# A change to a kernel

A Trainium2 kernel in raw Bass. Each change is traced through the code before it is run; then its result is given, and at the end why.

## The inputs

From the reference program:

~~~python
D_MODEL = 1024
BATCH = 1
SEQ = 256
DEPTH = 2
GRID_W = 64
CTX_LEN = 256
NA_HEADS = 8
NA_HEAD_DIM = 64
NA_WIN_ROWS = 8
NA_WIN_COLS = 16
NA_RPB_ROWS = 2 * NA_WIN_ROWS - 1
NA_RPB_COLS = 2 * NA_WIN_COLS - 1
GQA_HEADS = 8
GQA_KV_HEADS = 2
GQA_HEAD_DIM = 64
Q_BLOCK = 128
ROPE_THETA = 10000.0
HY_WIDTH = 512
HY_SHORT = 3
HY_FILTER_BANDS = 8
HY_FILTER_EMB = 1 + 2 * HY_FILTER_BANDS
HY_FILTER_HIDDEN = 64
HY_FAST_DECAY = 0.3
HY_SLOW_DECAY = 1.5
HY_DECAY_TARGET = 1e-2
PEER_HEADS = 8
PEER_NKEYS = 128
PEER_EXPERTS = PEER_NKEYS * PEER_NKEYS
PEER_DKEY = 256
PEER_TOPK = 16
PEER_CHUNK = 128
N_BRANCHES = 3
NA_WIDTH = NA_HEADS * NA_HEAD_DIM
GQA_Q_WIDTH = GQA_HEADS * GQA_HEAD_DIM
GQA_KV_WIDTH = GQA_KV_HEADS * GQA_HEAD_DIM
IN_SPLITS = (NA_WIDTH, NA_WIDTH, NA_WIDTH, GQA_Q_WIDTH, GQA_KV_WIDTH, GQA_KV_WIDTH, 3 * HY_WIDTH, N_BRANCHES * D_MODEL)
IN_COLS = sum(IN_SPLITS)
ALPHA = (2 * DEPTH) ** 0.25
BETA = (8 * DEPTH) ** -0.25
LN_EPS = 1e-5
RMS_EPS = 1e-6
~~~

The reference program's inputs, by name, type and shape:

~~~text
x: float32 [1, 256, 1024]
c: float32 [1, 1024]
ctx: float32 [1, 256, 1024]
c_ctx: float32 [1024]
w_ada: float32 [2, 1024, 6144]
b_ada: float32 [2, 6144]
w_in: float32 [2, 1024, 6912]
na_rpb: float32 [2, 8, 15, 31]
gqa_q_gain: float32 [2, 64]
gqa_k_gain: float32 [2, 64]
hy_short_w: float32 [2, 3, 1536]
hy_short_b: float32 [2, 1536]
hy_f_w1: float32 [2, 17, 64]
hy_f_b1: float32 [2, 64]
hy_f_freq1: float32 [2, 64]
hy_f_w2: float32 [2, 64, 64]
hy_f_b2: float32 [2, 64]
hy_f_freq2: float32 [2, 64]
hy_f_w3: float32 [2, 64, 1024]
hy_f_b3: float32 [2, 1024]
hy_bias: float32 [2, 512]
w_br_a: float32 [2, 512, 1024]
w_br_b: float32 [2, 512, 1024]
w_br_c: float32 [2, 512, 1024]
w_out: float32 [2, 1024, 1024]
ln1_g: float32 [2, 1024]
ln1_b: float32 [2, 1024]
peer_w_q: float32 [2, 1024, 2048]
peer_sub_keys: float32 [2, 2, 128, 128]
peer_u: float32 [2, 16384, 1024]
peer_v: float32 [2, 16384, 1024]
ln2_g: float32 [2, 1024]
ln2_b: float32 [2, 1024]
~~~

## The kernel

This version passes the check below. Parts that the changes do not touch are left out, as marked.

~~~python
import math
from contextlib import ExitStack
import numpy as np
import concourse.bass as bass
from concourse import mybir
f32 = mybir.dt.float32
f32r = mybir.dt.float32r
u32 = mybir.dt.uint32
ALU = mybir.AluOpType
ACT = mybir.ActivationFunctionType
AX = mybir.AxisListType
P = 128
D = 1024
KT = D // P
DEPTH = 2
TX = 256
NT = 2 * TX // P
# ... lines 18 to 26 left out
PEER_H, NKEYS, TOPK = 8, 128, 16
HP = 2 * PEER_H
SLOTS = PEER_H * TOPK
EXPERTS = NKEYS * NKEYS
# ... lines 31 to 34 left out
BC = 512
SC = 256
# ... lines 37 to 44 left out
NB = 8
# ... lines 46 to 48 left out
        self.eng, self.sem, self.n = eng, sem, 0
# ... lines 50 to 53 left out
def program(nc, a, scratch, out):
    ctx = ExitStack()
    with ctx:
        def sb(name, shape, dt=f32):
            return ctx.enter_context(nc.sbuf_tensor(name, shape, dt))
        def sem(name):
            return ctx.enter_context(nc.semaphore(name))
        arena_at = (nc.sbuf_base + 31) // 32 * 32
        arena = sb("arena", [P, 200 * 256])
        def at(kib, *dims, dt=None):
            n = int(np.prod(dims))
            o = int(kib * 256)
            assert o + n <= 200 * 256
            v = arena[:, o:o + n]
            if dt is not None:
                v = v.bitcast(dt)
            if len(dims) > 1:
                names = "abcde"[:len(dims)]
                v = v.rearrange(f"p ({' '.join(names)}) -> p {' '.join(names)}", **dict(zip(names, dims)))
            return v
        def placed(name, kib, *dims, dt=f32r):
            return nc.alloc_sbuf_tensor_at(name, [P, *dims], dt, offset=arena_at + int(kib * 1024))
        ps = ctx.enter_context(nc.psum_tensor("ps", [P, 8, 512], f32))
# ... lines 77 to 82 left out
        iota16 = sb("iota16", [P, TOPK])
# ... lines 84 to 87 left out
        h_parts = [placed("mixer_h_high", 16, KT, NT * P), placed("mixer_h_low", 32, KT, NT * P)]
        h_whole = placed("mixer_h", 32, KT, NT * P, dt=f32)
        raw = at(48, 2, KT, SC)
        w_parts = [[placed(f"mixer_w_{part}{i}", 64 + 16 * i + 8 * n, KT * SC) for n, part in enumerate(("high", "low"))]
                   for i in range(2)]
        S = dict(placed=placed, h_parts=h_parts, h_whole=h_whole, raw=raw, w_parts=w_parts, nc=nc, a=a, scratch=scratch, out=out, sb=sb, sem=sem, at=at, ps=ps, x=x, ident=ident,
                 ones=ones, ones_but_first=ones_but_first, rope_cos=rope_cos, rope_sin=rope_sin,
                 iota16=iota16, eps_ln=eps_ln, csilu=csilu)
# ... lines 96 to 123 left out
                    stage(l, {**S, "sem": stage_sem, "own": own})
# ... lines 125 to 127 left out
def modulation_and_filter(l, S):
    nc, a, at, ps = S["nc"], S["a"], S["at"], S["ps"]
    def sem(name):
        return S["sem"](f"{name}_f{l}")
    NBLK = 6 * D // BC
    x, ident = S["x"], S["ident"]
    h_parts, hT, raw, w_parts = S["h_parts"], S["h_whole"], S["raw"], S["w_parts"]
# ... lines 135 to 158 left out
    high_ready, low_ready = sem("block_high_ready"), sem("block_low_ready")
    xt_ps, h_raw, h_high, h_low = sem("xt_ps"), sem("h_raw"), sem("h_high"), sem("h_low")
# ... lines 161 to 172 left out
    with nc.Block() as block:
# ... lines 174 to 199 left out
        def _(act):
# ... lines 201 to 222 left out
            mod = S["scratch"]["mod"][l]
            act.wait_ge(ada_added, 2 * D // BC)
            act.dma_start(mod[:, 0:2 * D], brow[0:2, 0:2 * D]).then_inc(first_stored, 16)
# ... lines 226 to 231 left out
            for i in range(2):
                act.activation(w_parts[i][0][:], raw[:, i].rearrange("p k n -> p (k n)"), ACT.Copy).then_inc(high_ready, 1)
            for k in range(KT):
                act.wait_ge(h_raw, k + 1)
                act.activation(h_parts[0][:, k, :], hT[:, k, :], ACT.Copy).then_inc(h_high, 1)
        @block.vector
        def _(dve):
            step = Steps(dve, dve_step)
            if l == 0:
                dve.wait_ge(sig_ready, 1)
                dve.tensor_tensor(csilu[:], cin, csig, ALU.mult).then_inc(silu_ready, 1)
            arg, turns = hid[0:HID, 0], hid[0:HID, 1]
            def add_bias(b):
                part = b * BC // D
                dve.wait_ge(ada_ready, b + 1)
                dve.scalar_tensor_tensor(out=brow[0:2, b * BC:(b + 1) * BC], in0=ps[0:2, b % 2, :],
                                         scalar=1.0 if part in (1, 4) else 0.0, in1=brow[0:2, b * BC:(b + 1) * BC],
                                         op0=ALU.add, op1=ALU.add).then_inc(ada_added, 1)
# ... lines 250 to 262 left out
            for i in range(4):
                dve.wait_ge(k_ps, i + 1)
                dve.tensor_tensor(kk[:, i], ps[:, 2 + i, :], dec[:, i // 2], ALU.mult).then_inc(k_ready, 1)
# ... lines 266 to 268 left out
            for n, m in enumerate(SPECTRA):
                dve.wait_ge(spec_ps, n + 1)
                dve.tensor_tensor(ksp[:, m], ps[:, 2 + n % 4, :], rnorm, ALU.mult).then_inc(spec_ready, 1)
# ... lines 272 to 336 left out
        last = pe.matmul(out, left(i, k), right(j, k), start=(n == 0), stop=(n == len(pairs) - 1))
# ... lines 338 to 347 left out
def mixer(l, S):
    nc, a, at, ps, x, ident = S["nc"], S["a"], S["at"], S["ps"], S["x"], S["ident"]
    def sem(name):
        return S["sem"](f"{name}_m{l}")
    need_ctx = l < DEPTH - 1
    NS = 2 if need_ctx else 1
    NQ = NS * TX
    NQT = NQ // P
    placed = lambda name, kib, *dims, **kw: S["placed"](f"{name}_m{l}", kib, *dims, **kw)
    h_parts, raw, w_parts = S["h_parts"], S["raw"], S["w_parts"]
# ... lines 358 to 383 left out
    conv_in = at(196, 2, NQ)
    sg = at(192, 4, NQ)
    ys = (yaT, ybT, x0T)
    y_parts = [[placed(f"y{n}_high", 148 + 8 * n, CT, NQ), placed(f"y{n}_low", (132, 140, 124)[n], CT, NQ)]
               for n in range(3)]
    mT_parts = [placed("merged_high", 148, KT, NQ), placed("merged_low", 172, KT, NQ)]
    mT = placed("merged", 172, KT, NQ, dt=f32)
# ... lines 391 to 396 stand in the diff
    gains = sbn("gains", [P, 2, DH])
    pad = sbn("pad", [P, 2 * GRID_W])
    mask = sbn("mask", [P, GRID_W])
    ms, rs = sbn("ms", [P, NT, 10]), sbn("rs", [P, NT, 10])
    nmax, rsum = sbn("nmax", [P, 4]), sbn("rsum", [P, 4])
    stats, mv, sd = sbn("stats", [P, 2, 6]), sbn("mv", [P, 2]), sbn("sd", [P, 1])
    blocks = [("in", c0 + SC * i) for c0 in (X0, X1, XV, QB) for i in range(2)] + [("in", KVB)]
# ... lines 404 to 409 left out
    N_MAIN = len(blocks)
    OUT_COLS = (0, 2, 3, 1)
    blocks += [("out", SC * i) for i in OUT_COLS]
    N_BLOCKS = len(blocks)
    AHEAD = 2
# ... lines 415 to 419 left out
    high_ready, low_ready, block_used = sem("high_ready"), sem("low_ready"), sem("block_used")
    y_high, y_low = sem("y_high"), sem("y_low")
    merged_high, merged_low = sem("merged_high_ready"), sem("merged_low_ready")
# ... lines 423 to 430 left out
    uspec_ps, yspec_ready, ytime_ps, hy_done = sem("uspec_ps"), sem("yspec_ready"), sem("ytime_ps"), sem("hy_done")
    ms_ready, root_ready, qk_ready = sem("ms_ready"), sem("root_ready"), sem("qk_ready")
# ... lines 433 to 439 stand in the diff
    dve_step = sem("dve_step")
    jobs = [(kind, 2 * i + c, 2 * b + i, c * P, None) for b, kind in enumerate(("x0", "x1", "xv"))
            for i in range(2) for c in range(2)]
    jobs += [("qb", i, 6 + i, 0, t) for i in range(2) for t in range(NQT)] + [("kvb", 0, 8, 0, t) for t in range(NT)]
    jobs += [(kind, 2 * i + c, b + i, c * P, None) for b, kind in ((9, "qa"), (11, "ka"))
             for i in range(2) for c in range(2)]
    jobs += [("va", i, 13 + i, 0, t) for i in range(2) for t in range(NT)]
# ... lines 447 to 456 left out
    with nc.Block() as block:
        @block.sync
        def _(sp):
            def load(i):
                if i >= AHEAD + 2:
                    sp.wait_ge(low_ready, i - 1 - AHEAD)
                kind, c0 = blocks[i]
                if kind == "out":
                    src = a["w_out"][l].rearrange("(k p) n -> p k n", p=P)[:, :, c0:c0 + SC]
                    dst = raw[:, i % 2]
                elif kind == "in":
                    src = a["w_in"][l].rearrange("(p k) n -> p k n", k=KT)[:, :, c0:c0 + SC]
                    dst = raw[:, i % 2]
                else:
                    br, c0 = c0
                    src = a[("w_br_a", "w_br_b", "w_br_c")[br]][l].rearrange("(k p) n -> p k n", p=P)[:, :, c0:c0 + 2 * SC]
                    dst = raw[:, i % 2].rearrange("p k n -> p (k n)").rearrange("p (k n) -> p k n", k=CT)
                sp.dma_start(dst, src).then_inc(raw_in[i % 2], 16)
            load(AHEAD)
            sp.dma_start(F, a["k_fwd"][:, 0:4:2, 0:FREQ_TILES, :]).then_inc(dft_in, 16)
            sp.dma_start(G, a["k_inv"]).then_inc(dft_in, 16)
            for i in range(AHEAD + 1, N_PROJ):
                load(i)
            sp.wait_ge(rpb_step, 32)
            sp.wait_ge(hy_done, NS)
            for h in range(HEADS):
                for r in range(ROWS):
                    half, row = r % 2, h * RPB_R + 7 - r
                    sp.dma_start(bias[64 * half:64 * half + 64, h, r // 2, :].rearrange("p (a b) -> p a b", a=ROWS),
                                 S["scratch"]["rpb"][l][row:row + ROWS].rearrange("a p b -> p a b")).then_inc(bias_in, 16)
            for i in range(N_PROJ, N_MAIN):
                load(i)
            sp.wait_ge(o_ready, len(units))
            mod = S["scratch"]["mod"][l]
            for s in range(NS):
# ... lines 492 to 497 stand in the diff
            pool.wait_ge(high_ready, i + 1 - AHEAD)
            low(parts_of(i)[1][:], raw[:, i % 2].rearrange("p k n -> p (k n)"), parts_of(i)[0][:], low_ready)
        @block.gpsimd
        def _(pool):
# ... lines 502 to 512 left out
            def low(dst, whole, high, sem_):
                pool.tensor_tensor(dst, whole, high.bitcast(f32), ALU.subtract).then_inc(sem_, 1)
            for i in range(AHEAD, N_PROJ + 2):
                block_low(pool, low, i)
            for n in range(3):
                pool.wait_ge(y_high, n + 1)
# ... lines 519 to 535 stand in the diff
                act.dma_start(convw[:, j, :], a["hy_short_w"][l, j].rearrange("(c p) -> p c", p=P),
                               allow_slow_non_contiguous=True).then_inc(small_in, 16)
# ... lines 538 to 541 left out
            act.dma_start(gains[:, 0, :], a["gqa_q_gain"][l].partition_broadcast(P)).then_inc(small_in, 16)
            act.dma_start(gains[:, 1, :], a["gqa_k_gain"][l].partition_broadcast(P)).then_inc(small_in, 16)
            act.dma_start(mask[:], a["k_mask"]).then_inc(small_in, 16)
            act.wait_ge(small_in, 16 * N_SMALL)
            def high(i):
                act.wait_ge(raw_in[i % 2], 16 * (i // 2 + 1 - AHEAD // 2))
# ... lines 548 to 575 left out
            for t in range(NQT):
                act.wait_ge(un_ps, t + 1)
                act.activation(un[:, t, :], ps[:, 6 + t % 2, :], ACT.Copy).then_inc(un_ready, 1)
# ... lines 579 to 596 left out
            for v in range(NV + O_LAG + 1):
                if v < NV:
# ... lines 599 to 602 left out
                    act.activation(prob[:, v % 4, 0:n], ps[:, v % 4, 0:n], ACT.Exp, scale=SCALE, bias=nmax[:, v % 4:v % 4 + 1],
                                   accum_out=rsum[:, v % 4:v % 4 + 1]).then_inc(exp_ready, 1)
# ... lines 605 to 623 left out
            act.wait_ge(hy_done, NS)
            for n in range(3):
                act.activation(y_parts[n][0][:], ys[n], ACT.Copy).then_inc(y_high, 1)
            def high_of_merged(j0, j1):
                for j in range(j0, j1):
                    act.wait_ge(merged, 2 * KT + j + 1)
                    act.activation(mT_parts[0][:, j, :], mT[:, j, :], ACT.Copy).then_inc(merged_high, 1)
            for n in range(3 * KT):
                act.wait_ge(gate_ps, n + 1)
                if n >= 4:
                    act.wait_ge(merged, n - 3)
                act.activation(sg[:, n % 4, :], ps[:, n % 2, 0:NQ], ACT.Sigmoid).then_inc(gate_ready, 1)
                b = N_PROJ + 3 * (n // 4) + (n % 4) // 2
                if n % 2:
                    high(b + 2)
                if n % 4 == 3:
# ... lines 640 to 648 stand in the diff
                act.activation(sd[:], mv[:, 1:2], ACT.Sqrt, bias=S["eps_ln"][:]).then_inc(sd_ready, 1)
        @block.vector
        def _(dve):
# ... lines 652 to 689 left out
            for t in range(NT):
                h0 = 0 if t < NQT else 8
# ... lines 692 to 696 left out
            dve.tensor_scalar(ms[:], ms[:], 1.0 / DH, RMS_EPS, ALU.mult, ALU.add).then_inc(ms_ready, 1)
            dve.wait_ge(root_ready, 1)
            step(dve.reciprocal(rs[:], rs[:]))
            for t in range(NT):
                h0 = 0 if t < NQT else 8
# ... lines 702 to 726 left out
            dve.scalar_tensor_tensor(out=b3, in0=b3, scalar=1.0 / SCALE,
                                     in1=mask[:].unsqueeze(1).broadcast_to([P, HEADS * 2 * ROWS, GRID_W]),
                                     op0=ALU.mult, op1=ALU.add).then_inc(bias_ready, 1)
            for v in range(NV + 1):
                if v < NV:
# ... lines 732 to 739 left out
                    dve.tensor_scalar(nmax[:, v % 4:v % 4 + 1], nmax[:, v % 4:v % 4 + 1], SCALE, None, ALU.mult
                                      ).then_inc(max_ready, 1)
                if v >= 1:
                    w = v - 1
                    n = keys_of(units[w // 2][1])[1] * P
                    dve.wait_ge(exp_ready, w + 1)
# ... lines 746 to 751 stand in the diff
                dve.wait_ge(br_ps, n + 1)
                if b == 0:
                    dve.tensor_tensor(mT[:, j, :], sg[:, n % 4, :], ps[:, 2 + n % 2, 0:NQ], ALU.mult).then_inc(merged, 1)
# ... lines 755 to 760 stand in the diff
                r = resid[:, t % 2]
                y = ps[:, 2 * t:2 * t + 2, :].rearrange("p a b -> p (a b)")
                dve.tensor_tensor(r, y, g1[:, t // 2, :], ALU.mult).then_inc(res_ready, 1)
                dve.wait_ge(res_ready, t + 1)
                step(dve.scalar_tensor_tensor(out=r, in0=x[:, t, :], scalar=ALPHA, in1=r, op0=ALU.mult, op1=ALU.add))
                def root(ins):
# ... lines 767 to 772 stand in the diff
            def arrived(i):
                if i >= AHEAD:
                    pe.wait_ge(low_ready, i + 1 - AHEAD)
# ... lines 776 to 844 left out
            for t in range(NT):
                pe.wait_ge(qk_ready, t + 1)
                for part in ((0, 1) if t < NQT else (1,)):
                    n = gt_index(t, part)
                    if n < 2:
                        pe.wait_ge(yspec_ready, NS)
# ... lines 851 to 858 left out
            pe.wait_ge(gt_ready, gt_index(NT - 1, 1) + 1)
            pe.wait_ge(proj_act, len(jobs))
            pe.wait_ge(hy_done, NS)
            pe.wait_ge(bias_ready, 1)
            for v in range(NV + O_LAG + 1):
                if v < NV:
                    br, s, h = units[v // 2]
                    k0, n = keys_of(s)
# ... lines 867 to 883 left out
                if 0 <= o < NV and o % 2 == 1:
                    u = o // 2
                    br, s, h = units[u]
                    k0, n = keys_of(s)
# ... lines 888 to 909 left out
            def branch(n):
# ... lines 911 to 914 left out
                if n >= 2:
                    pe.wait_ge(merged, n - 1)
# ... lines 917 to 927 left out
            pe.wait_ge(merged, 3 * KT)
            pe.wait_ge(merged_low, KT)
# ... lines 930 to 936 left out
def peer(l, S):
    nc, a, at, ps, x, ident = S["nc"], S["a"], S["at"], S["ps"], S["x"], S["ident"]
    def sem(name):
        return S["sem"](f"{name}_p{l}")
    last_layer = l == DEPTH - 1
    NQT = 2 if last_layer else 4
    NS = NQT // 2
    NQ = NQT * P
# ... lines 945 to 977 stand in the diff
    idx_now = sbn("idx_now", [P, 2, NB], u32)
    act_in = sbn("act_in", [P, SLOTS])
    act_out = sbn("act_out", [P, SLOTS])
    stats, mv, sd = at(150, 2, 6), at(150.25, 2), at(150.5, 1)
# ... lines 982 to 989 stand in the diff
    idx_copied, slot_free = sem("idx_copied"), sem("slot_free")
    gathered = [sem(f"gathered{b}") for b in range(NB)]
    h_in_ps = sem("h_in_ps")
    u_used, v_by_pe, v_by_dve = sem("u_rows_used"), sem("v_rows_by_pe"), sem("v_rows_by_dve")
    gelu_ready, weight_ready, diag_ready = sem("gelu_ready"), sem("weight_ready"), sem("diag_ready")
    acc_read, var_ready, sd_ready, norm_done = sem("acc_read"), sem("var_ready"), sem("sd_ready"), sem("norm_done")
    stored = sem("stored")
    dve_step = sem("dve_step")
    U, V = 0, 1
    TURNS = SLOTS // NB
    DVE_BUFS = (1, 4, 6)
# ... lines 1001 to 1006 stand in the diff
    with nc.Block() as block:
        @block.sync
        def _(sp):
            mod = S["scratch"]["mod"][l]
            def load(r):
                if r >= 2:
# ... lines 1013 to 1025 stand in the diff
            sp.dma_start(ln_b, a["ln2_b"][l].partition_broadcast(P)).then_inc(vec_in, 16)
            if last_layer:
                for t in range(NQT):
                    sp.wait_ge(norm_done, t + 1)
                    sp.dma_start(S["out"][0, t * P:(t + 1) * P, :], x[:, t, :]).then_inc(stored, 16)
                sp.wait_ge(stored, 16 * NQT)
        @block.gpsimd
        def _(pool):
            tables = [a["peer_u"].rearrange("l e d -> (l e) d"), a["peer_v"].rearrange("l e d -> (l e) d")]
            def low(dst, whole, high, sem_):
                pool.tensor_tensor(dst, whole, high.bitcast(f32), ALU.subtract).then_inc(sem_, 1)
            def block_low(c):
                pool.wait_ge(high_ready, c + 1)
                split = lambda z: z.rearrange("p (k n) -> p k n", k=KT)
                low(split(w_parts[c % 2][1][:]), raw[:, c // 2 % 2, :, (c % 2) * P:(c % 2 + 1) * P],
                    split(w_parts[c % 2][0][:]), low_ready)
            for n in range(2 * NQT):
                part = (slice(None), slice(4 * (n % 2), 4 * (n % 2) + 4), slice(n // 2 * P, (n // 2 + 1) * P))
                pool.wait_ge(h_high, n + 1)
# ... lines 1045 to 1053 stand in the diff
                    if buf == 0:
                        pool.tensor_copy(idx_now[:, turn, :], idx[:, t % 2, bass.ds(i * (2 * NB) + b, NB)]
                                         ).then_inc(idx_copied, 1)
                        pool.wait_ge(idx_copied, i * 2 + ((2 * t + kind) * TURNS + turn + 1))
                    if first and turn == 0:
                        if kind == V:
                            pool.wait_ge(u_used, t * SLOTS + SLOTS - NB + b + 1)
                        elif t > 0:
                            pool.wait_ge(*v_used(t - 1, TURNS - 1, buf))
                    else:
                        if kind == U:
                            pool.wait_ge(u_used, i * (2 * NB) + (t * SLOTS + b - NB + 1))
                        else:
                            pool.wait_ge(*v_used(t, i * 2 + (turn - 1), buf))
                        pool.sem_inc(slot_free, 1)
# ... lines 1069 to 1087 stand in the diff
                act.activation(gate[:, t % 2], bv[:], ACT.Exp).then_inc(exp_out, 1)
# ... lines 1089 to 1094 stand in the diff
                if c >= 2:
                    act.wait_ge(q_ps, c - 1)
                act.activation(w_parts[c % 2][0][:].rearrange("p (k n) -> p k n", k=KT),
                               raw[:, c // 2 % 2, :, (c % 2) * P:(c % 2 + 1) * P], ACT.Copy).then_inc(high_ready, 1)
# ... lines 1099 to 1130 stand in the diff
                def diagonals(i, before=None):
                    for b in PE_BUFS:
                        if before:
                            act.wait_ge(*v_used(*before, b))
                        act.activation(diag[:, b, :], ident[:], ACT.Copy, scale=act_out[:, bass.ds(i * NB + b, 1)]
# ... lines 1136 to 1145 left out
                with act.Fori(FINISH + 1, TURNS) as i:
                    diagonals(i, (t, i - 1))
            take_root(act, NQT - 1)
# ... lines 1149 to 1158 stand in the diff
                step(ins)
                for j in range(n):
                    dve.max_index(pos[:, j, 0:8], top[:, j, 0:8], values[:, j, :])
                    ins = dve.match_replace(left[:, j, :], top[:, j, 0:8], values[:, j, :], LOWEST)
                step(ins)
                for j in range(n):
                    ins = dve.max(top[:, j, 8:16], left[:, j, :])
                step(ins)
                for j in range(n):
# ... lines 1168 to 1217 stand in the diff
                dve.wait_ge(v_by_pe, (t + 1) * PE_ROWS)
                dve.wait_ge(v_by_dve, (t + 1) * DVE_ROWS)
                dve.tensor_tensor(resid, ps[:, 2:4, :].rearrange("p a b -> p (a b)"), g2[:, t // 2, :], ALU.mult)
                dve.tensor_tensor(resid2, ps[:, 4:6, :].rearrange("p a b -> p (a b)"), g2[:, t // 2, :], ALU.mult
                                  ).then_inc(acc_read, 1)
            def add_rows(t, i):
                acc = ps[:, 4:6, :].rearrange("p a b -> p (a b)")
                for n, b in enumerate(DVE_BUFS):
                    dve.wait_ge(gathered[b], i * 16 + 16 * ((2 * t + 1) * TURNS + 1))
# ... lines 1227 to 1236 left out
            def finish(t):
                dve.wait_ge(acc_read, t + 1)
                step(dve.tensor_tensor(resid, resid, resid2, ALU.add))
                step(dve.scalar_tensor_tensor(out=resid, in0=x[:, t, :], scalar=ALPHA, in1=resid, op0=ALU.mult, op1=ALU.add))
                def root(ins):
# ... lines 1242 to 1261 stand in the diff
                dve.wait_ge(weight_ready, t + 1)
# ... lines 1263 to 1275 stand in the diff
                with dve.Fori(FINISH + 1, TURNS) as i:
                    add_rows(t, i)
                if t + 1 < NQT:
                    gates(t + 1)
            take_sum(NQT - 1)
            finish(NQT - 1)
            dve.wait_ge(norm_done, NQT)
        @block.tensor
# ... lines 1284 to 1292 stand in the diff
            pe.wait_ge(key_in, 16)
            for q in range(2):
                last = pe.transpose(ps[:, 0, q * P:(q + 1) * P], skn[:, q, :], ident[:])
# ... lines 1296 to 1322 stand in the diff
                def add_rows(i, first=False, last=False):
                    for n, b in enumerate(PE_BUFS):
                        pe.wait_ge(gathered[b], i * 16 + 16 * ((2 * t + 1) * TURNS + 1))
                        pe.wait_ge(diag_ready, i * len(PE_BUFS) + (t * PE_ROWS + n + 1))
                        for half in range(2):
                            ins = pe.matmul(ps[:, 2 + half, :], diag[:, b, :], rows[:, b, half * 512:(half + 1) * 512],
# ... lines 1329 to 1338 left out
def _constants():
# ... lines 1340 to 1349 left out
    N = 2 * L
    n = np.arange(L)
    pos = np.stack([n, (N - n) % N])
# ... lines 1353 to 1390 left out
def kernel(**inputs):
# ... lines 1392 to 1400 left out
    scratch = {
        "mod": [nc.dram_tensor(f"mod{l}", (2, 6 * D), f32, kind="Internal").ap() for l in range(DEPTH)],
        "rpb": [nc.dram_tensor(f"rpb{l}", (HEADS * RPB_R, GRID_W, GRID_W), f32, kind="Internal").ap() for l in range(DEPTH)],
# ... lines 1404 to 1407 left out
~~~

## The check

Each version is built for the chip and then run in the instruction-level simulator with its race detector on. The run must end, and the outputs must be finite and agree with the reference within bounds. A version can fail by a data race, a semaphore race, a deadlock, NaN or inf, wrong values, a read of memory that it has not written, or a refusal by the build. The simulator fills memory that was never written with NaN and refuses most reads of bytes that still belong to an earlier tile.

## Change 1, to the kernel above

~~~diff
--- before.py
+++ after.py
@@ -391,6 +391,8 @@
     g1 = at(96, 2, D)
     ln_g, ln_b = at(104, D), at(108, D)
     resid = at(112, 2, D)
+    mod2 = at(132, 2, 2, D)
+    h2 = at(48, NT, D)
     sbn = lambda n, shape: S["own"].enter_context(nc.sbuf_tensor(f"{n}_m{l}", shape, f32))
     convw = sbn("convw", [P, 4, 12])
     hyb = sbn("hyb", [P, CT])
@@ -433,7 +435,7 @@
     gt_ps, gt_ready = sem("gt_ps"), sem("gt_ready")
     scores_ps, max_ready, exp_ready, prob_ready = sem("scores_ps"), sem("max_ready"), sem("exp_ready"), sem("prob_ready")
     probT_ps, probT_ready, o_ps, o_ready = sem("probT_ps"), sem("probT_ready"), sem("o_ps"), sem("o_ready")
-    vec_in = sem("vec_in")
+    vec_in, mod2_in = sem("vec_in"), sem("mod2_in")
     gate_ps, gate_ready, br_ps, merged = sem("gate_ps"), sem("gate_ready"), sem("br_ps"), sem("merged")
     out_ps, res_ready, var_ready, sd_ready, norm_done = (sem("out_ps"), sem("residual_ready"), sem("var_ready"),
                                                          sem("sd_ready"), sem("norm_done"))
@@ -492,6 +494,10 @@
                 sp.dma_start(g1[:, s, :], mod[s, 2 * D:3 * D].partition_broadcast(P)).then_inc(vec_in, 16)
             sp.dma_start(ln_g, a["ln1_g"][l].partition_broadcast(P)).then_inc(vec_in, 16)
             sp.dma_start(ln_b, a["ln1_b"][l].partition_broadcast(P)).then_inc(vec_in, 16)
+            sp.wait_ge(merged, 2 * KT)
+            for s in range(NS):
+                sp.dma_start(mod2[:, 0, s, :], mod[s, 4 * D:5 * D].partition_broadcast(P)).then_inc(mod2_in, 16)
+                sp.dma_start(mod2[:, 1, s, :], mod[s, 3 * D:4 * D].partition_broadcast(P)).then_inc(mod2_in, 16)
             for i in range(N_MAIN, N_BLOCKS):
                 load(i)
         def block_low(pool, low, i):
@@ -519,17 +525,8 @@
                 low(y_parts[n][1][:], ys[n], y_parts[n][0][:], y_low)
             for i in range(N_PROJ + 2, N_MAIN - 1):
                 block_low(pool, low, i)
-            def low_of_merged(j0, j1):
-                for j in range(j0, j1):
-                    pool.wait_ge(merged_high, j + 1)
-                    low(mT_parts[1][:, j, :], mT[:, j, :], mT_parts[0][:, j, :], merged_low)
-            low_of_merged(0, 4)
-            for i in range(N_MAIN - 1, N_MAIN + 2):
+            for i in range(N_MAIN - 1, N_BLOCKS):
                 block_low(pool, low, i)
-            low_of_merged(4, 6)
-            block_low(pool, low, N_MAIN + 2)
-            low_of_merged(6, 8)
-            block_low(pool, low, N_MAIN + 3)
         @block.scalar
         def _(act):
             for j in range(3):
@@ -640,9 +637,8 @@
                     high(b + 3)
                 if n == 2 * KT + 4:
                     high_of_merged(0, 4)
-            high_of_merged(4, 6)
             high(N_MAIN + 2)
-            high_of_merged(6, 8)
+            high_of_merged(4, 8)
             high(N_MAIN + 3)
             for t in range(NQT):
                 act.wait_ge(var_ready, t + 1)
@@ -746,6 +742,10 @@
                     step(dve.reciprocal(rsum[:, w % 4:w % 4 + 1], rsum[:, w % 4:w % 4 + 1]))
                     dve.tensor_scalar(prob[:, w % 4, 0:n], prob[:, w % 4, 0:n], rsum[:, w % 4:w % 4 + 1], None, ALU.mult
                                       ).then_inc(prob_ready, 1)
+            def low_of_merged(j):
+                dve.wait_ge(merged_high, j + 1)
+                dve.tensor_tensor(mT_parts[1][:, j, :], mT[:, j, :], mT_parts[0][:, j, :].bitcast(f32), ALU.subtract
+                                  ).then_inc(merged_low, 1)
             for n in range(3 * KT):
                 b, j = n // KT, n % KT
                 dve.wait_ge(gate_ready, n + 1)
@@ -755,6 +755,11 @@
                 else:
                     step(dve.tensor_tensor(sg[:, n % 4, :], sg[:, n % 4, :], ps[:, 2 + n % 2, 0:NQ], ALU.mult))
                     dve.tensor_tensor(mT[:, j, :], mT[:, j, :], sg[:, n % 4, :], ALU.add).then_inc(merged, 1)
+                if n in (2 * KT + 5, 2 * KT + 6):
+                    low_of_merged(2 * (j - 5))
+                    low_of_merged(2 * (j - 5) + 1)
+            for j in range(4, KT):
+                low_of_merged(j)
             dve.wait_ge(vec_in, 16 * (NS + 2))
             for t in range(NQT):
                 dve.wait_ge(out_ps, t + 1)
@@ -767,6 +772,11 @@
                     ins.then_inc(var_ready, 1)
                     dve.wait_ge(sd_ready, t + 1)
                 layer_norm_tail(dve, root, step, r, stats[:], mv[:], sd[:], ln_g, ln_b, x[:, t, :]).then_inc(norm_done, 1)
+                dve.wait_ge(norm_done, t + 1)
+                dve.wait_ge(low_ready, N_BLOCKS - AHEAD)
+                dve.wait_ge(mod2_in, 32 * NS)
+                step(dve.tensor_tensor(h2[:, t, :], x[:, t, :], mod2[:, 0, t // 2, :], ALU.mult))
+                step(dve.tensor_tensor(h2[:, t, :], h2[:, t, :], mod2[:, 1, t // 2, :], ALU.add))
             dve.wait_ge(norm_done, NQT)
         @block.tensor
         def _(pe):
@@ -945,33 +955,32 @@
     placed = lambda name, kib, *dims, **kw: S["placed"](f"{name}_p{l}", kib, *dims, **kw)
     h_parts = [placed("h_high", 16, KT, NT * P), placed("h_low", 32, KT, NT * P)]
     hT = placed("h", 32, KT, NT * P, dt=f32)
-    raw = at(48, 2, KT, SC)
-    w_parts = [[placed(f"w_{part}{i}", 184 + 8 * i + 4 * n, KT * P) for n, part in enumerate(("high", "low"))]
+    h2 = at(48, NT, D)
+    raw = at(64, 2, KT, SC)
+    w_parts = [[placed(f"w_{part}{i}", 152 + 8 * i + 4 * n, KT * P) for n, part in enumerate(("high", "low"))]
                for i in range(2)]
     diag = at(32, NB, P)
-    h2 = at(64, NT, D)
     s_all = at(80, NT, HP, NKEYS)
-    s_left = at(112, HP, NKEYS)
-    cand = at(120, PEER_H, TOPK * TOPK)
-    cand_left = at(128, PEER_H, TOPK * TOPK)
+    s_left = at(112, 2, NKEYS)
+    cand = at(114, 1, TOPK * TOPK)
+    cand_left = at(116, 1, TOPK * TOPK)
+    qT = at(122, 2, 2, NT * P)
     onehot = at(136, SLOTS, TOPK)
     resid, resid2 = at(144, D), at(44, D)
     skn = at(148, 2, P)
     skT = at(149, 2, NKEYS)
-    mod2 = at(152, 2, 2, D)
     g2 = at(152, 2, D)
     ln_g, ln_b = at(160, D), at(164, D)
     rows = at(168, NB, D)
-    qT = at(168, 2, 4, NT * P)
     sbn = lambda n, shape, dt=f32: S["own"].enter_context(nc.sbuf_tensor(f"{n}_p{l}", shape, dt))
     tv = sbn("tv", [P, HP, TOPK])
     ti = sbn("ti", [P, HP, TOPK], u32)
     tif = at(148, HP, TOPK)
     bv = sbn("bv", [P, PEER_H, TOPK])
     bp = sbn("bp", [P, PEER_H, TOPK], u32)
-    part_i = at(37, 2, SLOTS, dt=u32)
-    part_f = at(38, 2, SLOTS)
-    chosen = at(39, 2, SLOTS)
+    part_i = at(118, 2, SLOTS, dt=u32)
+    part_f = at(119, 2, SLOTS)
+    chosen = at(120, 2, SLOTS)
     gsum = sbn("gsum", [P, PEER_H])
     gate = at(40, 2, PEER_H, TOPK)
     idx = sbn("idx", [P, 2, SLOTS], u32)
@@ -982,8 +991,8 @@
     raw_in = [sem(f"wq_in{i}") for i in range(2)]
     high_ready, low_ready = sem("wq_high_ready"), sem("wq_low_ready")
     h_high, h_low = sem("h_high"), sem("h_low")
-    mod_in, vec_in = sem("mod_in"), sem("vec_in")
-    h_ready, ht_ps, ht_ready = sem("h_ready"), sem("ht_ps"), sem("ht_ready")
+    vec_in = sem("vec_in")
+    ht_ps, ht_ready = sem("ht_ps"), sem("ht_ready")
     key_in, key_ps, key_ready = sem("key_in"), sem("key_ps"), sem("key_ready")
     q_ps, q_ready, s_ps, s_ready = sem("q_ps"), sem("q_ready"), sem("s_ps"), sem("s_ready")
     exp_in, exp_out, idx_ready = sem("exp_in"), sem("exp_out"), sem("idx_ready")
@@ -1001,6 +1010,7 @@
     PE_BUFS = tuple(b for b in range(NB) if b not in DVE_BUFS)
     PE_ROWS, DVE_ROWS = TURNS * len(PE_BUFS), TURNS * len(DVE_BUFS)
     LOOKUP, FINISH = PEER_H, PEER_H + 2
+    AHEAD = 2
     def v_used(t, turn, b):
         mine, sem_, rows_ = (PE_BUFS, v_by_pe, PE_ROWS) if b in PE_BUFS else (DVE_BUFS, v_by_dve, DVE_ROWS)
         return sem_, turn * len(mine) + (t * rows_ + mine.index(b) + 1)
@@ -1013,13 +1023,11 @@
                     sp.wait_ge(low_ready, 2 * (r - 1))
                 sp.dma_start(raw[:, r % 2], a["peer_w_q"][l].rearrange("(k p) n -> p k n", p=P)[:, :, r * SC:(r + 1) * SC]
                              ).then_inc(raw_in[r % 2], 16)
-            for s in range(NS):
-                sp.dma_start(mod2[:, 0, s, :], mod[s, 4 * D:5 * D].partition_broadcast(P)).then_inc(mod_in, 16)
-                sp.dma_start(mod2[:, 1, s, :], mod[s, 3 * D:4 * D].partition_broadcast(P)).then_inc(mod_in, 16)
+            load(0)
             sp.dma_start(skn, a["peer_sub_keys"][l].rearrange("q k d -> k q d")).then_inc(key_in, 16)
-            for r in range(8):
+            for r in range(1, PEER_H):
                 load(r)
-            sp.wait_ge(h_ready, NQT)
+            sp.wait_ge(q_ps, HP)
             for s in range(NS):
                 sp.dma_start(g2[:, s, :], mod[s, 5 * D:6 * D].partition_broadcast(P)).then_inc(vec_in, 16)
             sp.dma_start(ln_g, a["ln2_g"][l].partition_broadcast(P)).then_inc(vec_in, 16)
@@ -1045,9 +1053,6 @@
                 low(h_parts[1][part], hT[part], h_parts[0][part], h_low)
                 if n in (1, 3):
                     block_low(n // 2)
-            for c in range(2, HP):
-                block_low(c)
-            pool.wait_ge(s_ready, 4 * NQT)
             def gather(t, kind, i, first=False):
                 for b in range(2 * NB):
                     turn, buf = b // NB, b % NB
@@ -1069,19 +1074,29 @@
                     pool.indirect_dma_start(out=rows[:, buf, :], out_offset=None, in_=tables[kind],
                                             in_offset=bass.IndirectOffsetOnAxis(ap=idx_now[:, turn, buf:buf + 1], axis=0),
                                             ).then_inc(gathered[buf], 16)
-            for t in range(NQT):
-                pool.wait_ge(idx_ready, t + 1)
+            for c in range(2, 2 * AHEAD):
+                block_low(c)
+            for h in range(PEER_H):
+                for c in range(2 * (h + AHEAD), min(2 * (h + AHEAD + 1), HP)):
+                    block_low(c)
+                pool.wait_ge(idx_ready, h + 1)
+                gather(0, U, h, first=(h == 0))
+            gather(0, V, 0, first=True)
+            with pool.Fori(1, TURNS // 2) as i:
+                gather(0, V, i)
+            for t in range(1, NQT):
+                pool.wait_ge(idx_ready, PEER_H + t)
                 for kind in (U, V):
                     gather(t, kind, 0, first=True)
                     with pool.Fori(1, TURNS // 2) as i:
                         gather(t, kind, i)
         @block.scalar
         def _(act):
-            def scores_out(act, b):
+            def scores_out(act, h):
                 for t in range(NQT):
-                    n = b * NQT + t
+                    n = h * NQT + t
                     act.wait_ge(s_ps, n + 1)
-                    act.activation(s_all[:, t, 4 * b:4 * b + 4, :], ps[:, 4 + n % 4, :].rearrange("p (a b) -> p a b", b=P),
+                    act.activation(s_all[:, t, 2 * h:2 * h + 2, :], ps[:, 4 + n % 4, 0:2 * P].rearrange("p (a b) -> p a b", b=P),
                                    ACT.Copy).then_inc(s_ready, 1)
             def take_exp(act, t):
                 act.wait_ge(exp_in, t + 1)
@@ -1089,6 +1104,9 @@
             def take_root(act, t):
                 act.wait_ge(var_ready, t + 1)
                 act.activation(sd, mv[:, 1:2], ACT.Sqrt, bias=S["eps_ln"][:]).then_inc(sd_ready, 1)
+            def h_to_psum(t):
+                act.activation(ps[:, 0, :], h2[:, t, 0:512], ACT.Copy)
+                act.activation(ps[:, 1, :], h2[:, t, 512:1024], ACT.Copy).then_inc(h_in_ps, 1)
             def high(c):
                 if c % 2 == 0:
                     act.wait_ge(raw_in[c // 2 % 2], 16 * (c // 4 + 1))
@@ -1099,32 +1117,31 @@
             for n in range(2 * NQT):
                 t, k0 = n // 2, 4 * (n % 2)
                 act.wait_ge(ht_ps, n + 1)
-                part = (slice(None), slice(k0, k0 + 4), slice(t * P, (t + 1) * P))
-                act.activation(hT[part], ps[:, 4 + n % 4, :].rearrange("p (a b) -> p a b", b=P), ACT.Copy).then_inc(ht_ready, 1)
-                act.wait_ge(ht_ready, n + 1)
-                act.activation(h_parts[0][part], hT[part], ACT.Copy).then_inc(h_high, 1)
+                act.activation(h_parts[0][:, k0:k0 + 4, t * P:(t + 1) * P],
+                               ps[:, 4 + n % 4, :].rearrange("p (a b) -> p a b", b=P), ACT.Copy).then_inc(h_high, 1)
                 if n in (1, 3):
                     high(n // 2)
             act.wait_ge(key_ps, 1)
             act.activation(skT, ps[:, 0, 0:2 * P].rearrange("p (a b) -> p a b", b=P), ACT.Copy).then_inc(key_ready, 1)
-            for b in range(4):
-                for c in range(4 * b, 4 * b + 4):
+            act.wait_ge(key_ready, 1)
+            h_to_psum(0)
+            for h in range(PEER_H):
+                for c in (2 * h, 2 * h + 1):
                     act.wait_ge(q_ps, c + 1)
-                    if b >= 2 and c % 4 == 0:
-                        act.wait_ge(s_ps, NQT * (b - 1))
-                    act.activation(qT[:, b % 2, c % 4, 0:NQ], ps[:, 2 + c % 2, 0:NQ], ACT.Copy).then_inc(q_ready, 1)
+                    if h >= 2:
+                        act.wait_ge(s_ps, NQT * (h - 1))
+                    act.activation(qT[:, h % 2, c % 2, 0:NQ], ps[:, 2 + c % 2, 0:NQ], ACT.Copy).then_inc(q_ready, 1)
                     if c + 2 < HP:
                         high(c + 2)
-                if b >= 1:
-                    scores_out(act, b - 1)
-            scores_out(act, 3)
+                if h >= 1:
+                    scores_out(act, h - 1)
+            scores_out(act, PEER_H - 1)
             for t in range(NQT):
                 if t == 0:
                     take_exp(act, 0)
                 if t > 0:
                     act.wait_ge(u_used, t * SLOTS)
-                act.activation(ps[:, 0, :], h2[:, t, 0:512], ACT.Copy)
-                act.activation(ps[:, 1, :], h2[:, t, 512:1024], ACT.Copy).then_inc(h_in_ps, 1)
+                    h_to_psum(t)
                 act.wait_ge(u_used, (t + 1) * SLOTS)
                 act.activation(act_out[:], act_in[:], ACT.Gelu).then_inc(gelu_ready, 1)
                 act.wait_ge(weight_ready, t + 1)
@@ -1149,10 +1166,11 @@
         @block.vector
         def _(dve):
             step = Steps(dve, dve_step)
-            dve.wait_ge(mod_in, 32 * NS)
-            for t in range(NQT):
-                step(dve.tensor_tensor(h2[:, t, :], x[:, t, :], mod2[:, 0, t // 2, :], ALU.mult))
-                dve.tensor_tensor(h2[:, t, :], h2[:, t, :], mod2[:, 1, t // 2, :], ALU.add).then_inc(h_ready, 1)
+            for n in range(2 * NQT):
+                t, k0 = n // 2, 4 * (n % 2)
+                dve.wait_ge(ht_ps, n + 1)
+                dve.tensor_copy(hT[:, k0:k0 + 4, t * P:(t + 1) * P], ps[:, 4 + n % 4, :].rearrange("p (a b) -> p a b", b=P)
+                                ).then_inc(ht_ready, 1)
             def best16(values, left, top, pos, n):
                 for j in range(n):
                     ins = dve.max(top[:, j, 0:8], values[:, j, :])
@@ -1168,50 +1186,53 @@
                     ins = dve.max_index(pos[:, j, 8:16], top[:, j, 8:16], left[:, j, :])
                 step(ins)
             pair = lambda z, p: z.rearrange("p (h q) k -> p h q k", q=2)[:, :, p, :]
-            def top_k_of_heads(t, h0, n):
-                rows_ = slice(2 * h0, 2 * (h0 + n))
-                heads = slice(h0, h0 + n)
-                shape = [P, n, TOPK, TOPK]
-                best16(s_all[:, t, rows_], s_left[:, rows_], tv[:, rows_], ti[:, rows_], 2 * n)
-                dve.tensor_copy(tif[:, rows_], ti[:, rows_])
-                step(dve.tensor_tensor(cand[:, heads].rearrange("p h (i j) -> p h i j", i=TOPK),
-                                       pair(tv[:, rows_], 0).unsqueeze(3).broadcast_to(shape),
-                                       pair(tv[:, rows_], 1).unsqueeze(2).broadcast_to(shape), ALU.add))
-                best16(cand[:, heads], cand_left[:, heads], bv[:, heads], bp[:, heads], n)
+            def top_k_of_head(t, h):
+                halves, head = slice(2 * h, 2 * h + 2), slice(h, h + 1)
+                shape = [P, 1, TOPK, TOPK]
+                best16(s_all[:, t, halves], s_left, tv[:, halves], ti[:, halves], 2)
+                dve.tensor_copy(tif[:, halves], ti[:, halves])
+                step(dve.tensor_tensor(cand.rearrange("p h (i j) -> p h i j", i=TOPK),
+                                       pair(tv[:, halves], 0).unsqueeze(3).broadcast_to(shape),
+                                       pair(tv[:, halves], 1).unsqueeze(2).broadcast_to(shape), ALU.add))
+                best16(cand, cand_left, bv[:, head], bp[:, head], 1)
             def softmax_arguments():
                 step(dve.tensor_copy(gsum[:], bv[:, :, 0]))
                 dve.tensor_tensor(bv[:], bv[:], gsum[:].unsqueeze(2).broadcast_to([P, PEER_H, TOPK]), ALU.subtract
                                   ).then_inc(exp_in, 1)
-                pos = bp[:].rearrange("p h k -> p (h k)")
-                dve.tensor_scalar(part_i[:, 0, :], pos, 4, None, ALU.logical_shift_right)
-                step(dve.tensor_scalar(part_i[:, 1, :], pos, 15, None, ALU.bitwise_and))
-                step(dve.tensor_copy(part_f, part_i))
-            def look_up(p):
-                step(dve.tensor_tensor(onehot, part_f[:, p, :].unsqueeze(2).broadcast_to([P, SLOTS, TOPK]),
-                                       S["iota16"][:].unsqueeze(1).broadcast_to([P, SLOTS, TOPK]), ALU.is_equal))
-                oh = onehot.rearrange("p (h k) j -> p h k j", h=PEER_H)
-                step(dve.tensor_tensor(oh, oh, pair(tif, p).unsqueeze(2).broadcast_to([P, PEER_H, TOPK, TOPK]), ALU.mult))
-                step(dve.tensor_reduce(chosen[:, p, :], onehot, AX.X, ALU.add))
-            def experts(t):
-                step(dve.tensor_scalar(chosen[:, 0, :], chosen[:, 0, :], float(NKEYS), float(l * EXPERTS), ALU.mult, ALU.add))
-                step(dve.tensor_tensor(chosen[:, 0, :], chosen[:, 0, :], chosen[:, 1, :], ALU.add))
-                dve.tensor_copy(idx[:, t % 2, :], chosen[:, 0, :]).then_inc(idx_ready, 1)
+            def places(h0, n):
+                slots = slice(h0 * TOPK, (h0 + n) * TOPK)
+                pos = bp[:].rearrange("p h k -> p (h k)")[:, slots]
+                dve.tensor_scalar(part_i[:, 0, slots], pos, 4, None, ALU.logical_shift_right)
+                step(dve.tensor_scalar(part_i[:, 1, slots], pos, 15, None, ALU.bitwise_and))
+                step(dve.tensor_copy(part_f[:, :, slots], part_i[:, :, slots]))
+            def look_up(p, h0, n):
+                slots = slice(h0 * TOPK, (h0 + n) * TOPK)
+                oh = onehot[:, slots, :]
+                step(dve.tensor_tensor(oh, part_f[:, p, slots].unsqueeze(2).broadcast_to([P, n * TOPK, TOPK]),
+                                       S["iota16"][:].unsqueeze(1).broadcast_to([P, n * TOPK, TOPK]), ALU.is_equal))
+                by_head = oh.rearrange("p (h k) j -> p h k j", h=n)
+                step(dve.tensor_tensor(by_head, by_head, pair(tif[:, 2 * h0:2 * (h0 + n)], p).unsqueeze(2).broadcast_to(
+                    [P, n, TOPK, TOPK]), ALU.mult))
+                step(dve.tensor_reduce(chosen[:, p, slots], oh, AX.X, ALU.add))
+            def experts(t, h0, n):
+                slots = slice(h0 * TOPK, (h0 + n) * TOPK)
+                step(dve.tensor_scalar(chosen[:, 0, slots], chosen[:, 0, slots], float(NKEYS), float(l * EXPERTS),
+                                       ALU.mult, ALU.add))
+                step(dve.tensor_tensor(chosen[:, 0, slots], chosen[:, 0, slots], chosen[:, 1, slots], ALU.add))
+                dve.tensor_copy(idx[:, t % 2, slots], chosen[:, 0, slots]).then_inc(idx_ready, 1)
             def gates(t):
                 dve.wait_ge(exp_out, t + 1)
                 step(dve.tensor_reduce(gsum[:], gate[:, t % 2], AX.X, ALU.add))
                 step(dve.reciprocal(gsum[:], gsum[:]))
                 step(dve.tensor_tensor(gate[:, t % 2], gate[:, t % 2],
                                        gsum[:].unsqueeze(2).broadcast_to([P, PEER_H, TOPK]), ALU.mult))
-            for b in range(4):
-                dve.wait_ge(s_ready, b * NQT + 1)
-                top_k_of_heads(0, 2 * b, 2)
-            dve.wait_ge(s_ready, 4 * NQT)
-            softmax_arguments()
-            look_up(0)
-            look_up(1)
-            experts(0)
-            gates(0)
-            dve.wait_ge(vec_in, 16 * (NS + 2))
+            def first_tile(h):
+                dve.wait_ge(s_ready, h * NQT + 1)
+                top_k_of_head(0, h)
+                places(h, 1)
+                look_up(0, h, 1)
+                look_up(1, h, 1)
+                experts(0, h, 1)
             def take_sum(t):
                 if t > 0:
                     dve.wait_ge(norm_done, t)
@@ -1242,20 +1263,32 @@
                     ins.then_inc(var_ready, 1)
                     dve.wait_ge(sd_ready, t + 1)
                 layer_norm_tail(dve, root, step, resid, stats, mv, sd, ln_g, ln_b, x[:, t, :]).then_inc(norm_done, 1)
+            def dot(t, i):
+                for b in range(NB):
+                    dve.wait_ge(gathered[b], i * 16 + 16 * (t * 2 * TURNS + 1))
+                    dve.scalar_tensor_tensor(out=rows[:, b, :], in0=rows[:, b, :], scalar=1.0,
+                                             in1=ps[:, 0:2, :].rearrange("p a b -> p (a b)"),
+                                             op0=ALU.mult, op1=ALU.mult,
+                                             accum_out=act_in[:, bass.ds(i * NB + b, 1)]).then_inc(u_used, 1)
             for t in range(NQT):
-                dve.wait_ge(h_in_ps, t + 1)
-                if t > 0:
+                if t == 0:
+                    for h in range(AHEAD):
+                        first_tile(h)
+                    dve.wait_ge(h_in_ps, 1)
+                    for h in range(PEER_H):
+                        dot(0, 2 * h)
+                        dot(0, 2 * h + 1)
+                        if h + AHEAD < PEER_H:
+                            first_tile(h + AHEAD)
+                    softmax_arguments()
+                    gates(0)
+                    dve.wait_ge(vec_in, 16 * (NS + 2))
+                else:
+                    dve.wait_ge(h_in_ps, t + 1)
                     take_sum(t - 1)
                     dve.wait_ge(diag_ready, t * PE_ROWS)
-                def dot(i):
-                    for b in range(NB):
-                        dve.wait_ge(gathered[b], i * 16 + 16 * (t * 2 * TURNS + 1))
-                        dve.scalar_tensor_tensor(out=rows[:, b, :], in0=rows[:, b, :], scalar=1.0,
-                                                 in1=ps[:, 0:2, :].rearrange("p a b -> p (a b)"),
-                                                 op0=ALU.mult, op1=ALU.mult,
-                                                 accum_out=act_in[:, bass.ds(i * NB + b, 1)]).then_inc(u_used, 1)
-                with dve.Fori(0, TURNS) as i:
-                    dot(i)
+                    with dve.Fori(0, TURNS) as i:
+                        dot(t, i)
                 dve.wait_ge(gelu_ready, t + 1)
                 dve.tensor_tensor(act_out[:], act_out[:], gate[:, t % 2].rearrange("p h k -> p (h k)"), ALU.mult
                                   ).then_inc(weight_ready, 1)
@@ -1263,13 +1296,14 @@
                 for turn in range(FINISH + 1):
                     if t + 1 < NQT:
                         if turn < PEER_H:
-                            top_k_of_heads(t + 1, turn, 1)
+                            top_k_of_head(t + 1, turn)
                         elif turn == LOOKUP:
                             softmax_arguments()
-                            look_up(0)
+                            places(0, PEER_H)
+                            look_up(0, 0, PEER_H)
                         elif turn == LOOKUP + 1:
-                            look_up(1)
-                            experts(t + 1)
+                            look_up(1, 0, PEER_H)
+                            experts(t + 1, 0, PEER_H)
                     if turn == FINISH and t > 0:
                         finish(t - 1)
                     add_rows(t, turn)
@@ -1284,9 +1318,9 @@
         def _(pe):
             for n in range(2 * NQT):
                 t, k0 = n // 2, 4 * (n % 2)
-                pe.wait_ge(h_ready, t + 1)
                 if n >= 4:
                     pe.wait_ge(ht_ready, n - 3)
+                    pe.wait_ge(h_high, n - 3)
                 for k in range(4):
                     last = pe.transpose(ps[:, 4 + n % 4, k * P:(k + 1) * P], h2[:, t, (k0 + k) * P:(k0 + k + 1) * P], ident[:])
                 last.then_inc(ht_ps, 1)
@@ -1296,27 +1330,27 @@
             last.then_inc(key_ps, 1)
             pe.wait_ge(h_low, 2 * NQT)
             pe.wait_ge(key_ready, 1)
-            def scores(b):
-                pe.wait_ge(q_ready, 4 * (b + 1))
+            def scores(h):
+                pe.wait_ge(q_ready, 2 * (h + 1))
                 for t in range(NQT):
-                    n = b * NQT + t
+                    n = h * NQT + t
                     if n >= 4:
                         pe.wait_ge(s_ready, n - 3)
-                    for c in range(4):
-                        last = pe.matmul(ps[:, 4 + n % 4, c * P:(c + 1) * P], qT[:, b % 2, c, t * P:(t + 1) * P],
-                                         skT[:, c % 2, :], start=True, stop=True)
+                    for c in range(2):
+                        last = pe.matmul(ps[:, 4 + n % 4, c * P:(c + 1) * P], qT[:, h % 2, c, t * P:(t + 1) * P],
+                                         skT[:, c, :], start=True, stop=True)
                     last.then_inc(s_ps, 1)
-            for b in range(4):
-                for c in range(4 * b, 4 * b + 4):
+            for h in range(PEER_H):
+                for c in (2 * h, 2 * h + 1):
                     pe.wait_ge(low_ready, c + 1)
                     if c >= 2:
                         pe.wait_ge(q_ready, c - 1)
                     w = [z[:].rearrange("p (k n) -> p k n", k=KT) for z in w_parts[c % 2]]
                     split_product(pe, ps[:, 2 + c % 2, 0:NQ], lambda p, k: w[p][:, k, :],
                                   lambda p, k: h_parts[p][:, k, 0:NQ], KT).then_inc(q_ps, 1)
-                if b >= 1:
-                    scores(b - 1)
-            scores(3)
+                if h >= 1:
+                    scores(h - 1)
+            scores(PEER_H - 1)
             for t in range(NQT):
                 if t > 0:
                     pe.wait_ge(acc_read, t)
~~~

### Trace

1. Hunks in order.
 - Mixer buffers: adds `mod2` at 132 and `h2` at 48, plus semaphore `mod2_in`.
 - Mixer sync: waits `merged` 16, then sends 2·NS DMAs to `mod2`, then the out loads.
 - Mixer pool: loses `low_of_merged`; its last block lows run straight through.
 - Mixer scalar: `high(N_MAIN + 2)` now precedes `high_of_merged(4, 8)`.
 - Mixer vector: gains `low_of_merged`, and writes `h2` after each norm.
 - Peer buffers: `h2`, `raw`, `w_parts`, `qT`, `part_i`, `part_f` and `chosen` move; `s_left`, `cand` and `cand_left` shrink; `mod2` goes.
 - Peer semaphores: `mod_in` and `h_ready` go.
 - Peer sync: `load(0)` comes first; g2 waits `q_ps` 16.
 - Peer pool: block lows interleave with per-head gathers.
 - Peer scalar: reads `ps` straight into `h_parts[0]`; `h_to_psum(0)` is early; scores go per head.
 - Peer vector: copies `ps` to `hT`; per-head top-k, lookup and dot.
 - Peer tensor: drops the `h_ready` wait, adds an `h_high` wait, and does two score columns per head.

2. Mixer `mod2`, 132 to 148 KiB at 4096 floats. It covers `y0_low` (132) and `y1_low` (140), each 4·512·4 = 8 KiB. Sync waits `merged` 16, and merge n=15 follows `br_ps` 16, so branches 0 and 1 are finished. y2_low ends at 132. The lines of `branch` and `parts_of` are left out, so which bytes the out slots take stays unseen.

3. Can sync's `merged` 16 wait block scalar? For n ≤ 15 the highest block is N_PROJ + 3·3 + 1 + 3 = N_PROJ+13. N_MAIN is N_PROJ+18 and is first needed at n=23. Merge 16 therefore needs no out block.

4. Vector `low_of_merged`. At n=21 it waits `merged_high` 2. Scalar runs `high_of_merged(0, 4)` at its n=20, needing `merged` up to 20, which vector posts at n=19. Scalar posts gate 22 only after that. At n=22 it takes 2 and 3. After the loop, 4 to 7 need scalar's `high_of_merged(4, 8)`, behind `high(N_MAIN + 2)`. The old code also had that high ahead of items 6 and 7, while the tensor engine already waited `merged_low` KT. The chain is satisfiable. The low result replaces `mT` at 172 after scalar has read it.

5. Mixer `h2`, 48 to 64, lies on `raw`. `dve.wait_ge(low_ready, N_BLOCKS - AHEAD)` covers every low, each following its high, so all readers of `raw` are done. `norm_done` t+1 orders x, and `mod2_in` 32·NS counts both DMAs per s. Each product passes through `step`.

6. Peer space. s_all is 80–112, s_left 112–113, cand 114–115, cand_left 116–117, part_i 118, part_f 119, chosen 120–121, qT 8 KiB at 122–130, onehot 136–144, w_parts 152–168, rows 168–200. g2 and the norm vectors share 152–168 with w_parts, and `sp.wait_ge(q_ps, HP)` puts them after the last product. The moved `part_i` group leaves h_low's bytes, so early heads do not touch them.

7. Could the interleaved gathers deadlock?
 - Pool does lows 0–3, then 4 and 5, then waits `idx_ready` 1. Scores of head 0 need products through c=3 and high 5; load(2) needs low 2. Satisfied.
 - Gather 0, b=8..15, needs `u_used` 1..8 from `dot(0, 0)`, after `first_tile(1)`. That needs products 4 and 5 (low 6, already done) and high 7, whose load(3) needs low 4. Satisfied.
 - Middle: head 2 needs low 8, issued before gather 1; gather 1 reaches `u_used` 24, which is dot 2, after first_tile(2). Satisfied.
 - Last: lows 14 and 15 are issued at h=5. Gather 7 reaches `u_used` 120, dot 14. V first waits 121..128. `idx_ready` 8, then 8+t, matches the increments.

8. `h_to_psum(0)` writes banks 0 and 1. Bank 0 was read by scalar for skT, and `act.wait_ge(key_ready, 1)` closes that. Products use banks 2 and 3, scores 4–7.

9. Peer opening, question: who writes `hT`, and who waits for it? Formerly scalar wrote `hT[part]`, waited `ht_ready` n+1, then wrote `h_parts[0]` with `h_high`. `h_high` thus carried the `hT` write. Now vector does `dve.wait_ge(ht_ps, n + 1)` and `dve.tensor_copy(hT...)` with `ht_ready`. Scalar waits only `ht_ps` n+1 and posts `h_high` from PSUM.

10. Pool's lines stay `pool.wait_ge(h_high, n + 1)` followed directly by `low(h_parts[1][part], hT[part], h_parts[0][part], h_low)`. The file numbering puts the wait at 1044 and the low at 1045, the hunk's first context line, so nothing fits between. Pool does not wait on `ht_ready` here.

11. Can another chain order them?
 - n=0: `h_high` 1 follows `ht_ps` 1; vector's copy also follows `ht_ps` 1. The two are parallel.
 - n=3: `h_high` 4 carries `ht_ps` 4; the tensor engine has no `ht_ready` wait before n=4.
 - n=7: `ht_ps` 8 carries `ht_ready` 4, copies 0..3 only, not copy 7.

 Pool's read of `hT[:, 0:4, 0:128]` at 32 KiB is thus unordered with vector's write. Pool also writes `h_parts[1]` over the same bytes, since both start at 32, so a late vector copy could overwrite the low part. The Trainium skill's architecture page says engines run in parallel and synchronize only through semaphores, and none joins these two.

12. Same place: scalar and vector both read bank 4+n%4 after the same `ht_ps` increment. The Trainium skill's PSUM page counts a ScalarE read against a VectorE read on one bank and quadrant as a collision. Whether the simulator flags two reads is not shown; it is the same class of fault.

13. Remaining places. The tensor engine reuses banks after `ht_ready` and `h_high` n−3, both readers covered. qT[h%2] waits `s_ps` NQT·(h−1), which covers head h−2. `tif` on skn follows `key_ps` through the scores.

14. Weighing. The missing order on `hT` exists on every schedule, in layer 0's peer, at n=0. Wrong or stale values could follow from it, but the race detector should report the unordered pair first. The mixer changes before it closed where printed. Forecast: a data race between vector's `hT` copy and pool's subtraction.

Verdict before the run: it fails with a data race (chance of passing: 3 in 100).

### Result

The version failed with a data race.

~~~text
PsumBankConflict: PSUM bank conflict (core 0): Activation READ(ps) and the earlier DVE READ(ps) both use PSUM bank 4, partitions 0-31, and nothing orders them: the earlier instruction is DVE instruction #529 and engine Activation is only synchronized with DVE instructions through #528.
Prior Instruction I-9078 : DVE TensorCopy wait:S[ht_ps_p0]>=1 out=[dt.float32@h_p0_5794_set:[[4096, 128], [512, 4], [1, 128]]] in=[dt.float32@ps_set+2048:[[4096, 128], [1, 512]]]  update:S[ht_ready_p0]++1
Current Instruction I-8105 : ACT Activation wait:S[ht_ps_p0]>=1 out=[dt.float32r@h_high_p0_5792_set:[[4096, 128], [512, 4], [1, 128]]] in=[dt.float32@ps_set+2048:[[4096, 128], [1, 512]], 0, 1, 0] func=ActivationFunctionType.Copy  update:S[h_high_p0]++1
~~~

## Trying a fix

Step 12 found this: the first ACT read (I-8105) and DVE copy #529 (I-9078) both wait only `ht_ps_p0` >= 1 and read bank 4. Steps 9 to 11 found the unordered `hT` read by Pool; ACT waiting on `ht_ready` orders both.

~~~diff
--- before.py
+++ after.py
@@ -1117,5 +1117,5 @@
             for n in range(2 * NQT):
                 t, k0 = n // 2, 4 * (n % 2)
-                act.wait_ge(ht_ps, n + 1)
+                act.wait_ge(ht_ready, n + 1)
                 act.activation(h_parts[0][:, k0:k0 + 4, t * P:(t + 1) * P],
                                ps[:, 4 + n % 4, :].rearrange("p (a b) -> p a b", b=P), ACT.Copy).then_inc(h_high, 1)
~~~

`ht_ready` n+1 follows `ht_ps` n+1, so ACT reads each bank after DVE, and `h_high` n+1 then carries the finished `hT` copy to Pool. The tensor engine's `h_low` wait now also covers DVE's last bank reads before the scores. No cycle arises, as DVE waits only `ht_ps` there. The risk is a later fault that this one hid, in the interleaved gathers or the moved buffers; the recounted thresholds hold. Chance of passing: 84 in 100.

The patched version passed the check.

The run confirms that one changed wait cures the reported conflict; the patched version was not run on a chip. By the code it also orders Pool's `hT` read and the first scores, which no run tested alone. The patch keeps vector's copy and scalar's direct PSUM read, and puts the two in order on each bank; scalar may still read one bank while vector copies the next. `pe.wait_ge(ht_ready, n - 3)` is now implied by the `h_high` wait beside it and could go.

## Why change 1 failed

The deciding rule is the checker's: two engines' accesses to one PSUM bank and the same 32-partition quadrant need an order, reads included. The Trainium skill's PSUM page says the same of a ScalarE read against a VectorE read. Before the change scalar alone read these banks while the transposes filled them.

A chip would be harmed if the reads overlap: that page reports an error status (1004) and mostly wrong data for colliding readers. This kernel on a chip: not run.

The trace in hindsight. The forecast before the first run was right that a race would fail the version, but its headline pair was not the reported one: step 14 chose "vector's `hT` copy and pool's subtraction". Step 12 had the reported pair and left open "Whether the simulator flags two reads"; the result settles that it does. Step 14's "should report the unordered pair first" is false for the `hT` pair.

The missing order on `hT` in steps 9 to 11 follows from the code but no message confirms it. The patched version lacks that fault, because `h_high` now follows `ht_ready`.

Step 13's "both readers covered" holds for the transposes only. In the failing version the tensor engine waits `ht_ready` up to 2·NQT − 4 at most, and the first scores in banks 4 to 7 follow `h_low` and `q_ready`, neither of which carries vector's last four copies. Those scores were therefore unordered with vector's reads of the same banks, a further fault that the trace missed and the message does not report. In the patched version `h_low` carries those copies, as the try's forecast said.

Step 2 left the out slots open on unprinted lines, and step 3's N_PROJ+18 rests on such lines too.

To carry over. When a change gives one PSUM bank and quadrant a second engine, be it a reader or a writer, check that a wait or a chain of waits orders the two engines' accesses, and that every later user of each result still waits, directly or through a chain of waits, on the engine that now writes it.
